# A change to a kernel

A Trainium2 kernel in raw Bass. Each change is traced through the code before it is run; then its result is given, and at the end why.

## The inputs

From the reference program:

~~~python
D_MODEL = 1024
BATCH = 1
SEQ = 256
DEPTH = 2
CHUNK = 64
N_A_LAYERS = DEPTH // 2
N_B_LAYERS = DEPTH - N_A_LAYERS
GMLP_BLOCK = 128
GMLP_WIDTH = D_MODEL
GMLP_GROUPS = 8
GMLP_GROUP_DIM = GMLP_WIDTH // GMLP_GROUPS
N_HEADS = 16
HEAD_DIM = D_MODEL // N_HEADS
LEFT_CHUNKS = 8
BAND = (LEFT_CHUNKS + 1) * CHUNK
PAD = LEFT_CHUNKS * CHUNK
REL_CLIP = 128
REL_SIZE = 2 * REL_CLIP + 1
D_FF = ((8 * D_MODEL // 3 + 127) // 128) * 128
CONV_WIDTH = 3
EPS = 1e-6
NEG_INF = -1e30
PLE_DIM = 256
SB_HEADS = 8
SB_HEAD_DIM = 64
SB_WIDTH = SB_HEADS * SB_HEAD_DIM
RW_HEADS = 8
RW_HEAD_DIM = 64
RW_WIDTH = RW_HEADS * RW_HEAD_DIM
RW_DECAY_LORA = 64
RW_AAA_LORA = 64
RW_GATE_LORA = 160
RW_GN_EPS = 64e-5
RW_IN = 3 * RW_WIDTH + RW_DECAY_LORA + RW_AAA_LORA + RW_GATE_LORA
HYB_IN = 3 * SB_WIDTH + RW_IN
HYB_OUT = SB_WIDTH + RW_WIDTH
MLA_HEADS = 16
MLA_NOPE = 64
MLA_ROPE = 32
MLA_V = 64
MLA_Q_RANK = 384
MLA_KV_RANK = 256
MLA_DOWN = MLA_Q_RANK + MLA_KV_RANK + MLA_ROPE
def setup_inputs(seed=0):
    out = dict(first_inputs(seed))
    for name, value in second_inputs(seed + 1).items():
        if name != "x":
            out[name + "_2"] = value
    return out
def setup_inputs(seed=0):
    import zlib
    import numpy as np
    out = dict(_drawn_inputs(seed))
    spreads = {}
    factors = {'a_v_norm_g': 5.007,
     'a_b_s': 7.592,
     'kv_norm_g': 8.0,
     'b_norm_g': 8.0,
     'f_conv_b': 5.26,
     'ffn_conv_b_2': 8.0,
     'ple_gate_norm_2': 5.866,
     'rw_a0_2': 4.227,
     'rw_k_k_2': 2.999,
     'rw_ln_w_2': 3.168,
     'rw_ln_b_2': 8.0,
     'mla_q_norm_2': 8.0,
     'mla_kv_norm_2': 5.198}
    for name, (base, spread) in spreads.items():
        noise = np.random.default_rng([zlib.crc32(name.encode()), seed]).standard_normal(out[name].shape)
        drawn = base * np.exp(spread * noise) if base else spread * noise
        out[name] = __import__('jax').numpy.asarray(drawn.astype(out[name].dtype))
    for name, factor in factors.items():
        out[name] = (out[name] * factor).astype(out[name].dtype)
    return out
~~~

## The kernel

This version passes the check below. Parts that the changes do not touch are left out, as marked.

~~~python
from contextlib import ExitStack
import numpy as np
import concourse.bass as bass
from concourse import mybir
F32 = mybir.dt.float32
F32R = mybir.dt.float32r
I32 = mybir.dt.int32
ALU = mybir.AluOpType
ACT = mybir.ActivationFunctionType
AX_X = mybir.AxisListType.X
P = 128
T = 256
# ... lines 13 to 25 left out
RBLK = 4
# ... lines 27 to 39 left out
_VECS = [("a_norm", 8), ("a_vnorm", 8), ("kv_norm", 8), ("b_norm", 8), ("f_norm0", 8), ("f_norm1", 8),
# ... lines 41 to 44 left out
         ("rw_mu", 15), ("rw_a0", 4), ("rw_kk", 4), ("rw_ka", 4), ("rw_rk", 4), ("rw_lnw", 4), ("rw_lnb", 4),
# ... lines 46 to 51 left out
OUT_GATED, OUT_FF0, OUT_KV, OUT_Q, OUT_FF1, OUT_HY, OUT_FF2, OUT_PL0, OUT_FF3, OUT_PL1 = range(10)
N_GM, N_FF0, N_AT, N_FF1, N_HY, N_FF2, N_PL0, N_ML, N_FF3, N_PL1, N_FIN2 = range(11)
EARLY = {N_GM: ("a_norm", 4), N_FF0: ("f_norm0", 2), N_AT: ("kv_norm", 3), N_FF1: ("f_norm1", 2), N_HY: ("at_norm0", 3),
         N_FF2: ("ff_norm0", 2), N_ML: ("at_norm1", 3), N_FF3: ("ff_norm1", 2)}
# ... lines 56 to 62 stand in the diff
GATE_BANK = (4, 6, 7, 5)
K_BANK, V_BANK, O_BANK = (3, 7, 0, 1, 2, 3, 7, 0), (1, 2, 3, 7), (0, 1, 6, 7)
UNITS = ((0, 1), (1, 2), (2, 4), (4, 6), (6, 8))
BESIDE = 8
# ... lines 67 to 91 left out
def build(nc, stream, x_t, vecs, wst, bsp, rel, hyc, w0, lora, mlc, pos, p_t, out):
    with ExitStack() as ctx:
        def sem(name):
            return ctx.enter_context(nc.semaphore(name))
        def sb(name, shape, dt=F32, where=ctx):
            return where.enter_context(nc.sbuf_tensor(name, shape, dt))
# ... lines 98 to 110 left out
        with ExitStack() as ph:
            xt = sb("xt", [P, KD, T], where=ph)
# ... lines 113 to 150 left out
            xt_flat = xt[:].rearrange("p k t -> p (k t)")
# ... lines 152 to 161 left out
            with ExitStack() as f:
# ... lines 163 to 165 left out
                pend = sb("pend", [P, RBLK, NRCH], where=f)
                om_mu = sb("om_mu", [P, 15], where=f)
                fin_rs = sb("fin_rs", [P, T], where=f)
                slot = [sb(f"slot{i}", [P, RBLK, T], where=f) for i in range(12)]
        with ExitStack() as f:
            lora_w = sb("lora_w", [P, 4, 512], where=f)
            slot += [sb(f"slot{i}", [P, RBLK, T], where=f) for i in range(12, 16)]
        w0b, wlal = w0_wlal[:, 0:512], w0_wlal[:, 512:768]
        sb_l = [xB_late[:, 768 * i:768 * i + 768].rearrange("p (i n) -> p i n", i=2) for i in range(2)]
        sb_ls = [t.rearrange("p (i n) -> p i n", i=2) for t in (
            w0_wlal[:], lora_w[:, 0:2].rearrange("p k n -> p (k n)")[:, 0:768])]
        sb_q, sb_k, sb_v = slot[7], slot[10], slot[11][:].rearrange("p b t -> p (b t)").rearrange("p (a n) -> p a n", a=2)
        h_after, h_tri, h_sum, h_mean = [hcon[:, P * i:P * i + P] for i in range(4)]
        h_cum = hcon[:, 4 * P:6 * P]
        m_d, m_dt, m_ot, m_strict, m_incl = [hcon[:, 6 * P + 64 * i:6 * P + 64 * i + 64] for i in range(5)]
        ps = ctx.enter_context(nc.psum_tensor("ps", [P, 8, 512], F32))
        eye, ones = eye_ones[:, 0:P], eye_ones[:, P:2 * P]
        def half(bank, h):
            return ps[:, bank, T * h:T * h + T]
        def col(name, j=0, n=1):
            return vec[:, VC[name] + j:VC[name] + j + n]
        def dcol(name, j, off):
            if isinstance(j, int):
                return col(name, off + j)
# ... lines 190 to 206 left out
        sq_made = sem("sq_made")
        ss_summed = sem("ss_summed")
        sq_added = sem("sq_added")
# ... lines 210 to 217 stand in the diff
        raw_hi = sem("raw_hi")
        raw_lo = sem("raw_lo")
        raw_scaled = sem("raw_scaled")
# ... lines 221 to 236 left out
        hy_landed, lora_landed = sem("hy_landed"), sem("lora_landed")
        hy_evac, hy_lin, hy_mixed = sem("hy_evac"), sem("hy_lin"), sem("hy_mixed")
# ... lines 239 to 241 left out
        (mu_ready, lora_in, w_proj, a_proj, w_arg, w_sig, a_sig, cum_made, decay_made, kk_made, kk_sq, kk_ss, kk_max,
         kk_rn, rk_made, rk_sum, factors, imdt_made, bonus_made) = [sem(n) for n in (
             "mu_ready", "lora_in", "w_proj", "a_proj", "w_arg", "w_sig", "a_sig", "cum_made", "decay_made", "kk_made",
# ... lines 245 to 267 left out
        def mixed_block(j):
            if j < 3:
                return gl[:, j - 1, :] if j else wlal
# ... lines 271 to 277 stand in the diff
            return xB if n in (N_FF1, N_HY, N_ML) else xA
        def flat(i):
            return slot[i][:].rearrange("p b t -> p (b t)")
        class Own:
            def __init__(self, eng, s):
                self.eng, self.s, self.n = eng, s, 0
            def mark(self, ins):
                ins.then_inc(self.s, 1)
                self.n += 1
                return self.n
            def wait(self, n=None):
                self.eng.wait_ge(self.s, self.n if n is None else n)
        class Chunk:
            def __init__(self, first, it=None):
                self.first, self.it, self.slot = first, it, first % RING
            def count(self, more):
                return self.first + more if self.it is None else self.it * RING + (self.first + more)
            def landed(self):
                n = 16 * (self.first // RING + 1)
                return n if self.it is None else self.it * 16 + n
            def ahead(self):
                if self.it is None and self.first + AHEAD >= NCH:
                    return None
                return Chunk(self.first + AHEAD, self.it)
# ... lines 302 to 312 left out
        def _(sp):
# ... lines 314 to 341 left out
            for b in range(4):
                sp.wait_ge(xt_made, FINAL_XT + b + 1)
                sp.dma_start(out[:, 2 * b:2 * b + 2], xt[:, 2 * b:2 * b + 2]).then_inc(stored, 16)
            sp.wait_ge(stored, 64)
        @block.gpsimd
        def _(pool):
            def add_squares(n):
                pool.wait_ge(sq_made, 4 * n + 2)
                nc.gpsimd.tensor_tensor(xt[:, 0:2, :], xt[:, 0:2, :], xt[:, 2:4, :], ALU.add).then_inc(sq_added, 1)
                if n in FOLDED:
                    pool.wait_ge(sq_made, 4 * n + 3)
                    pool.wait_ge(sq_added, ADDED_BY[n] + 1)
                    nc.gpsimd.tensor_tensor(xt[:, 0:2, :], xt[:, 0:2, :], xt[:, 4:6, :], ALU.add).then_inc(sq_added, 1)
            nc.gpsimd.memset(wsT[:, 0, :], 0.0).then_inc(cleared, 1)
            add_squares(N_GM)
            pool.wait_ge(sq_added, ADDED_BY[N_GM] + 2)
# ... lines 358 to 361 left out
            pool.wait_ge(h_updated, 8)
            pool.dma_start(at_bias[:], rel).then_inc(bias_landed, 16)
            pool.wait_ge(sq_added, ADDED_BY[N_AT] + 2)
# ... lines 365 to 370 stand in the diff
            pool.wait_ge(x_lo_made, 5 * (OUT_HY + 1))
            pool.dma_start(lora_w[:], lora).then_inc(lora_landed, 16)
            add_squares(N_FF2)
# ... lines 374 to 386 left out
        def _(act):
            own = Own(act, act_own)
            def split_hi(c):
                if c is None:
                    return
                act.wait_ge(raw_landed[c.slot], c.landed())
                at_least(act, chunk_used, c.count(1 - RING))
                nc.scalar.activation(w_hi[c.slot][:], raw[c.slot][:], ACT.Copy).then_inc(hi_made, 1)
            def inverse_root(dst, sums, width, made):
                own.mark(nc.scalar.activation(dst, sums, ACT.Ln, bias=col("eps"), scale=1.0 / width))
                own.wait()
                nc.scalar.activation(dst, dst, ACT.Exp, scale=-0.5).then_inc(made, 1)
            def round_early(n, b):
                for k in (2 * b, 2 * b + 1):
                    last = nc.scalar.activation(early_tile(n)[:, k, 0, :], hT[:, k, :], ACT.Copy,
                                                scale=col(EARLY[n][0], k))
                last.then_inc(raw_hi, 1)
            def square(n, b, preload=True):
# ... lines 405 to 409 left out
                nc.scalar.activation(xt[:, 2 * b:2 * b + 2, :], hT[:, 2 * b:2 * b + 2, :],
                                     ACT.Square).then_inc(sq_made, 1)
# ... lines 412 to 415 left out
            def root_norm(n):
                act.wait_ge(ss_summed, n + 1)
                inverse_root(rs[:], half(4, 0), D, rs_made)
            def round_unit(o, dst, u):
                lo, hi = UNITS[u]
                act.wait_ge(xt_made, 8 * o + hi)
                nc.scalar.activation(dst[:, lo:hi, 0, :], xt[:, lo:hi, :], ACT.Copy).then_inc(x_hi_made, 1)
# ... lines 423 to 433 left out
            def ffn(f, n):
                c0, base, both = C0[f"up{f}"], PAIRS * f, f < 2
                goff = KF if both else 0
                def linear(acc, bank, q, off):
                    for b in range(2):
                        j = 2 * q + b if isinstance(q, int) else q * 2 + b
                        last = nc.scalar.activation(acc[:, b, :], half(bank, b), ACT.Identity,
                                                    bias=dcol(f"cb{f}", j, off),
# ... lines 442 to 450 left out
                def pair(q, par, cu, cg, first=False, second=False):
# ... lines 452 to 454 left out
                    elif not first:
# ... lines 456 to 530 left out
            def square_x(b):
                nc.scalar.activation(xt[:, 2 * b:2 * b + 2, :], hT[:, 2 * b:2 * b + 2, :], ACT.Square).then_inc(sq_made, 1)
# ... lines 533 to 542 left out
            own.wait()
# ... lines 544 to 547 left out
            own.wait()
# ... lines 549 to 587 left out
            def qkv_copy(g):
# ... lines 589 to 592 left out
                elif g < 8:
# ... lines 594 to 648 left out
            for b in range(4):
                square(N_HY, b)
                for k in (2 * b, 2 * b + 1):
                    last = nc.scalar.activation(slot[2 + k // 4][:, k % 4, :], hT[:, k, :], ACT.Square, scale=col("fin1", k))
                last.then_inc(fin_sq, 1)
            split_hi(Chunk(c0).ahead())
            act.wait_ge(ss_summed, N_HY + 1)
            inverse_root(fin_rs[:], half(4, 0), D, fin_made)
            act.wait_ge(fin_mean, 1)
            inverse_root(rs[:], rs[:], 1, rs_made)
            split_hi(Chunk(c0 + 1).ahead())
            round_x(OUT_HY, xA)
            def log_parts(u):
# ... lines 662 to 665 left out
                own.mark(nc.scalar.activation(buf, z, ACT.Abs))
                own.wait()
                own.mark(nc.scalar.activation(buf, buf, ACT.Exp, scale=-1.0))
                own.wait()
                nc.scalar.activation(buf, buf, ACT.Ln, bias=1.0).then_inc(stick_made, 1)
            def weights(u):
                act.wait_ge(arg_made, u + 1)
                nc.scalar.activation(sb_ls[u % 2][:], sb_ls[u % 2][:], ACT.Exp).then_inc(w_made, 1)
            def round_sb(u):
# ... lines 675 to 681 stand in the diff
                act.wait_ge(chunk_used, c0 + g + 1)
                if g < EARLY[N_HY][1]:
                    act.wait_ge(raw_scaled, SCALED_AT[N_HY] + g + 1)
                two = ps[:, hy_bank(g), :].rearrange("p (b t) -> p b t", b=2)
                if g < 8:
                    for b in range(2 if g < 7 else 1):
                        last = nc.scalar.activation(mixed_block(2 * g + b), half(hy_bank(g), b), ACT.Copy,
                                                    scale=om_mu[:, 2 * g + b:2 * g + b + 1])
                    last.then_inc(hy_lin, 1)
                elif g in (8, 10):
                    nc.scalar.activation(sb_q[:, g - 8:g - 6, :], two, ACT.Copy, scale=0.125).then_inc(hy_evac, 1)
                elif g in (9, 11):
# ... lines 694 to 715 stand in the diff
                nc.scalar.activation(flat(3)[:, 512 * t:512 * t + 512], flat(3)[:, 512 * t:512 * t + 512],
# ... lines 717 to 741 stand in the diff
            log_parts(0)
            hy_copy(10)
            log_parts(1)
            hy_copy(11)
# ... lines 746 to 749 left out
            hy_copy(12)
# ... lines 751 to 753 left out
            hy_copy(13)
# ... lines 755 to 788 left out
            for b in range(2):
                act.wait_ge(y_var, b + 1)
                own.mark(nc.scalar.activation(slot[14][:, 2 * b:2 * b + 2, :],
                                              ps[:, b, :].rearrange("p (b t) -> p b t", b=2), ACT.Ln,
                                              bias=col("gn_eps")))
                own.wait()
# ... lines 795 to 812 left out
            def ple(i):
# ... lines 814 to 827 left out
                for g in range(4):
# ... lines 829 to 831 left out
                    elif i:
                        square(n + 1, 2, preload=False)
                        act.wait_ge(gate_half, 1)
                        nc.scalar.activation(pl_sg[1][:, 0, :], half(5, 0), ACT.Sigmoid).then_inc(g_on, 1)
                        act.wait_ge(chunk_used, c.count(1))
                        nc.scalar.activation(pl_sg[1][:, 1, :], half(1, 0), ACT.Sigmoid).then_inc(g_on, 1)
# ... lines 838 to 842 left out
                    nc.scalar.activation(pl_sg[g % 2][:], ps[:, GATE_BANK[g], :].rearrange("p (b t) -> p b t", b=2),
                                         ACT.Sigmoid).then_inc(g_on, 1)
# ... lines 845 to 856 left out
            def latent(s):
# ... lines 858 to 860 left out
                nc.scalar.activation(xt[:, b:b + n, :], two, ACT.Square).then_inc(c_evac, 1)
                for k, h in ((((2, 0),), (), ((0, 0), (1, 1)))[s]):
                    nc.scalar.activation(xA[:, k, 0, :], half(s, h), ACT.Copy, scale=col("q_norm", k)).then_inc(lq_hi, 1)
                if s < 2:
                    nc.scalar.activation(xA[:, 3 + s, 0, :], half(s, 1 - s), ACT.Copy,
                                         scale=col("c_norm", s)).then_inc(kv_hi, 1)
            def latent_roots():
# ... lines 868 to 870 left out
                own.wait()
# ... lines 872 to 941 left out
        def _(dve):
            own = Own(dve, dve_own)
            def link(ins):
                own.mark(ins)
                own.wait()
            def split_lo(c):
                if c is None:
                    return
                dve.wait_ge(hi_made, c.count(1))
                nc.vector.tensor_tensor(w_lo[c.slot][:], raw[c.slot][:], w_hi[c.slot][:].bitcast(F32),
                                        ALU.subtract).then_inc(lo_made, 1)
            def root(n):
                dve.wait_ge(rs_made, n + 1)
            def fold_squares(n):
                dve.wait_ge(sq_made, 4 * n + 4)
                dve.wait_ge(sq_added, ADDED_BY[n] + 2)
                nc.vector.tensor_tensor(xt[:, 6:8, :], xt[:, 6:8, :], xt[:, 0:2, :], ALU.add).then_inc(sq_folded, 1)
# ... lines 959 to 1002 left out
            def scale_early(n, i, c, bank):
                dve.wait_ge(chunk_used, c + 1)
                two = ps[:, bank, :].rearrange("p (b t) -> p b t", b=2)
                nc.vector.tensor_tensor(two, two, rs[:].unsqueeze(1).broadcast_to([P, 2, T]),
                                        ALU.mult).then_inc(raw_scaled, 1)
            def add_quarter(b, bank):
                nc.vector.tensor_tensor(hT[:, 2 * b:2 * b + 2, :], hT[:, 2 * b:2 * b + 2, :],
                                        ps[:, bank, :].rearrange("p (b t) -> p b t", b=2),
                                        ALU.add).then_inc(h_updated, 1)
# ... lines 1012 to 1021 left out
            def ffn(f, n):
# ... lines 1023 to 1027 left out
                def convolve(acc, bank, q, off, nth):
                    for b in range(2):
                        j = q * 2 + b
                        nc.vector.scalar_tensor_tensor(out=acc[:, b, 2:T], in0=half(bank, b)[:, 0:T - 2],
                                                       scalar=dcol(f"cw{f}", j, off), in1=acc[:, b, 2:T],
                                                       op0=ALU.mult, op1=ALU.add).then_inc(tap_done, 1)
                    for b in range(2):
                        j = q * 2 + b
                        dve.wait_ge(tap_done, q * taps + (tap0 + nth + b + 1))
                        last = nc.vector.scalar_tensor_tensor(out=acc[:, b, 1:T], in0=half(bank, b)[:, 0:T - 1],
                                                              scalar=dcol(f"cw{f}", j, off + nblk),
                                                              in1=acc[:, b, 1:T], op0=ALU.mult, op1=ALU.add)
# ... lines 1040 to 1056 left out
                def pair(q, par, cu, cg, first=False, second=False):
                    product_first = second and f == 2
                    if first:
                        for i in range(2):
                            scale_early(n, i, c0 + i, i)
                    elif product_first:
# ... lines 1063 to 1098 left out
                for b in range(4):
                    if b < 3:
                        dve.wait_ge(down_bank, 3 * f + b + 1)
                    else:
                        dve.wait_ge(chunk_used, d0 + PAIRS)
                    add_quarter(b, 4 + b)
                    if n + 1 in EARLY and b:
# ... lines 1106 to 1125 stand in the diff
                    split_lo(Chunk(C0["at_k"]).ahead())
            def biased_max(a, m, bias, sign, by=None):
                dve.wait_ge(scored, KD * a + m + 1)
                if m >= 3:
                    dve.wait_ge(prob_turned, KD * a + m - 2)
                pr, st = probs[a][m % 3], stats[a]
                for i in range(2):
                    for t, (lo, hi) in enumerate(((0, P), (P, 384))):
                        n = 4 * m + 2 * i + t
                        last = nc.vector.tensor_tensor_reduce(pr[:, i, lo:hi], ps[:, 4 + i, lo:hi], bias(i, t), sign, 3e38,
                                                              ALU.add, ALU.min, st[:, 0, n:n + 1])
# ... lines 1137 to 1179 left out
            for g in range(2):
                scale_early(N_GM, g, g, g)
            for g in range(2):
                split_lo(Chunk(g + 1).ahead())
            def v_sums(g):
                dve.wait_ge(gm_evac, g + 3)
                for t in range(2):
                    own.mark(nc.vector.tensor_tensor_reduce(
                        gm_junk[:], vnat[:, t, T * g:T * g + T], vnat[:, t, T * g:T * g + T], 1.0, 0.0, ALU.mult,
                        ALU.add, gm_sum[:, 4 * t + g:4 * t + g + 1]))
                    own.wait()
# ... lines 1191 to 1194 left out
            nc.vector.tensor_reduce(gm_rs[:, 2:4], gm_sum[:].rearrange("p (t g) -> p t g", t=2), AX_X,
                                    ALU.add).then_inc(gm_sums, 1)
            dve.wait_ge(gm_std, 1)
            nc.vector.tensor_scalar(vnat[:, 0, :], vnat[:, 0, :], gm_rs[:, 0:1], None, ALU.mult).then_inc(gm_scaled, 1)
            scale_early(N_GM, 2, 6, 2)
            for k in range(KD):
                if k == 6:
                    scale_early(N_GM, 3, 7, 3)
# ... lines 1203 to 1208 left out
                xk = xt[:, k, :].rearrange("p (n i) -> p n i", n=2)
                link(nc.vector.scalar_tensor_tensor(
                    out=xk, in0=half(4 + k // 2, k % 2).rearrange("p (n i) -> p n i", n=2), scalar=col("a_vnorm", k),
# ... lines 1212 to 1214 left out
                nc.vector.tensor_tensor(xt[:, k, :], xt[:, k, :], uT[:, k, :], ALU.mult).then_inc(xt_made, 1)
# ... lines 1216 to 1229 left out
            scale_early(N_AT, 0, C0["at_k"], 0)
            scale_early(N_AT, 1, C0["at_k"] + 1, 1)
            split_lo(Chunk(C0["at_k"] + 1).ahead())
            scale_early(N_AT, 2, C0["at_k"] + 2, 2)
# ... lines 1234 to 1273 left out
            link(nc.vector.tensor_tensor(col("at_norm0", 0, KD), col("fin1", 0, KD), col("at_norm0", 0, KD), ALU.mult))
            ffn(1, N_FF1)
            c0 = C0["hy"]
            dve.wait_ge(fin_made, 1)
            link(nc.vector.scalar_tensor_tensor(out=rs[:], in0=half(4, 1), scalar=1.0 / D, in1=fin_rs[:], op0=ALU.mult,
                                                op1=ALU.mult))
            nc.vector.tensor_tensor(rs[:], rs[:], fin_rs[:], ALU.mult).then_inc(fin_mean, 1)
            split_lo(Chunk(c0).ahead())
            nc.vector.tensor_scalar(om_mu[:], col("rw_mu", 0, 15), -1.0, 1.0, ALU.mult, ALU.add).then_inc(mu_ready, 1)
            root(N_HY)
# ... lines 1284 to 1298 left out
            def add_after(u):
                dve.wait_ge(after_made, u + 1)
                nc.vector.tensor_tensor(sb_ls[u % 2][:], sb_ls[u % 2][:],
                                        ps[:, 4 + 2 * (u % 2):6 + 2 * (u % 2), 0:384], ALU.add).then_inc(arg_made, 1)
# ... lines 1303 to 1309 left out
            def shift(g):
                dve.wait_ge(hy_lin, g + 1)
                for b in range(2 if g < 7 else 1):
                    dst = mixed_block(2 * g + b)
                    last = nc.vector.scalar_tensor_tensor(out=dst[:, 1:T], in0=half(hy_bank(g), b)[:, 0:T - 1],
# ... lines 1315 to 1346 stand in the diff
            for b in range(RBLK):
                own.mark(nc.vector.tensor_scalar(slot[9][:, b, :], slot[4][:, b, :], -1.0, col("rw_ka", b),
                                                 ALU.add, ALU.mult))
# ... lines 1350 to 1355 stand in the diff
                                                      scalar=col("rw_rk", b), in1=slot[1][:, b, :], op0=ALU.mult,
                                                      op1=ALU.mult)
# ... lines 1358 to 1369 stand in the diff
            nc.vector.tensor_copy(pend[:], slot[5][:].rearrange("p b (c t) -> p b c t", c=NRCH)[:, :, :, RCH - 1]).then_inc(factors, 1)
            split_lo(Chunk(c0 + 8).ahead())
            dve.wait_ge(hy_mixed, 8)
# ... lines 1373 to 1401 left out
            def with_eye(i, dst, factor):
                for b in range(2):
                    dve.wait_ge(mat_done, 2 * MADE_AT.get(i, i) + b + 1)
                    nc.vector.scalar_tensor_tensor(out=part(dst, b), in0=halves(i, b), scalar=float(factor),
                                                   in1=wide(eye64), op0=ALU.mult, op1=ALU.add).then_inc(mat_dve, 1)
# ... lines 1407 to 1418 left out
            for b in range(2):
                nc.vector.scalar_tensor_tensor(out=part(11, b), in0=part(10, b), scalar=-1.0, in1=wide(eye64),
                                               op0=ALU.mult, op1=ALU.add).then_inc(imdt_made, 1)
            with_eye(8, 2, 1)
            for k in range(KD):
                nc.vector.scalar_tensor_tensor(out=hT[:, k, :], in0=hT[:, k, :], scalar=col("fin1", k), in1=fin_rs[:],
                                               op0=ALU.mult, op1=ALU.mult).then_inc(fin_scaled, 1)
# ... lines 1426 to 1432 left out
            states = [flat(10)[:, 256 * i:256 * i + 256].rearrange("p (b i) -> p b i", b=RBLK) for i in range(3)]
            small = lambda bank: ps[:, bank, 0:256].rearrange("p (b i) -> p b i", b=RBLK)
            uall = slot[11][:].rearrange("p c (b i) -> p c b i", b=RBLK)
            for c in range(NRCH):
# ... lines 1437 to 1442 left out
                if 1 <= c < 3:
                    dve.wait_ge(g_out, c)
                    for k in (2 * c - 2, 2 * c - 1):
                        nc.vector.scalar_tensor_tensor(out=slot[9][:, k, :], in0=slot[9][:, k, :], scalar=col("rw_lnb", k),
                                                       in1=slot[4][:, k, :], op0=ALU.add, op1=ALU.mult).then_inc(bonus_made, 1)
# ... lines 1448 to 1450 left out
                fade = pend[:, :, c:c + 1].broadcast_to([P, RBLK, 64])
# ... lines 1452 to 1466 left out
            for b in range(2):
                own.wait()
# ... lines 1469 to 1471 left out
                nc.vector.tensor_tensor(y, y, slot[9][:, 2 * b:2 * b + 2, :], ALU.add).then_inc(ro_made, 1)
# ... lines 1473 to 1477 left out
            for g in range(4):
# ... lines 1479 to 1481 left out
                if g == 0:
                    dve.wait_ge(fin_scaled, KD)
# ... lines 1484 to 1495 left out
            def gate_tail(n):
                for b in range(2):
# ... lines 1498 to 1500 left out
                    nc.vector.tensor_tensor(xt[:, 6 + b, :], hT[:, 6 + b, :], hT[:, 6 + b, :], ALU.mult).then_inc(tail_sq, 1)
                    gained(6 + b)
            def ple(i):
# ... lines 1504 to 1507 left out
                for evacs, to, by in ((2, 0, 2), (4, 4, 6), (4, 4, 0)):
                    dve.wait_ge(e_evac, 4 * i + evacs)
                    if by == 0:
                        own.wait()
# ... lines 1512 to 1522 left out
                own.wait()
                for g in range(4):
# ... lines 1525 to 1532 left out
                    nc.vector.tensor_tensor(hT[:, 2 * g:2 * g + 2, :], hT[:, 2 * g:2 * g + 2, :], pl_sg[g % 2][:],
                                            ALU.add).then_inc(h_updated, 1)
# ... lines 1535 to 1644 left out
            own.wait()
# ... lines 1646 to 1650 left out
        def _(pe):
# ... lines 1652 to 1659 left out
            def plain(out, lhsT, rhs, start=True, stop=True):
                return nc.tensor.matmul(out, lhsT, rhs, start=start, stop=stop, skip_group_check=True)
# ... lines 1662 to 1666 left out
            def square_sums(n, quarters):
                for b in quarters:
                    if b == 0:
                        pe.wait_ge(sq_added, ADDED_BY[n] + 1)
                    elif b == 2:
                        pe.wait_ge(sq_made, 4 * n + 3)
# ... lines 1673 to 1681 left out
            def sum_folded(n):
                pe.wait_ge(sq_folded, FOLD_AT[n] + 1)
                plain(half(4, 0), ones, xt[:, 6, :], True, False)
                last = plain(half(4, 0), ones, xt[:, 7, :], False, True)
                if n == N_HY:
                    pe.wait_ge(fin_folded, 1)
# ... lines 1688 to 1797 left out
            def x_sums():
                pe.wait_ge(eye_landed, 16)
                sum_folded(N_GM)
                for t in range(2):
                    for k in (6, 7):
                        last = plain(ps[:, 5, t:t + 1], xt[:, k, P * t:P * t + P], ones[:, 0:1], k == 6 and t == 0, k == 7)
# ... lines 1804 to 1825 left out
            def scores(m):
# ... lines 1827 to 1829 left out
                rows2 = [slice(64 * i, 64 * i + 64) for i in range(2)]
# ... lines 1831 to 1880 left out
            wide_chunk(Chunk(C0["at_o"]), 4, xA, ready_o, {2: lambda: mixes(6, 7)})
            for g in range(1, 4):
                wide_chunk(Chunk(C0["at_o"] + g), 4 + g, xA)
# ... lines 1884 to 1894 stand in the diff
                    r = slice(64 * i, 64 * i + 64)
                    plain(ps[:, bank, 0:T], sb_k[r, u, 0:P], sb_q[r, u, :])
                    last = plain(ps[:, bank, T:384], sb_k[r, u, P:T], sb_q[r, u, P:T])
# ... lines 1898 to 1916 left out
            def head_sums(bank, src, mat_, signal, ready):
                for b in range(RBLK):
                    ready(b)
                    last = plain(half(bank + b // 2, b % 2), mat_, slot[src][:, b, :])
                    if b % 2:
                        last.then_inc(signal, 1)
            stick_in = {10: {2: lambda: stick_scores(0), 5: lambda: stick_scores(1)},
                        11: {5: lambda: stick_after(0)},
# ... lines 1925 to 1936 stand in the diff
                    continue
                elif g < EARLY[N_HY][1]:
                    wide_chunk(Chunk(c0 + g), hy_bank(g), early_tile(N_HY))
                elif g >= 12:
                    natural_chunk(Chunk(c0 + g), hy_bank(g), xA, None, stick_in[g])
# ... lines 1942 to 1966 stand in the diff
                    head_sums(6, 9, h_sum, rk_sum, lambda b: pe.wait_ge(rk_made, b // 2 + 1) if b % 2 == 0 else None)
            def tile(d, hf, p, c):
                return slot[d][64 * hf:64 * hf + 64, p, RCH * c:RCH * c + RCH]
            def product(i, lhs, rhs, needs, used=None):
                for b in range(2):
# ... lines 1972 to 1977 left out
                    elif i < BESIDE and 2 * i + b >= 3:
                        j, h = divmod(2 * i + b - 3, 2)
                        wait_mat(pe, j, EVACS.get(j, 1) * (h + 1))
                    for p in (2 * b, 2 * b + 1):
                        for c in range(NRCH):
                            at = ((p % 2) * NRCH + c) * RCH
                            for hf in range(2):
                                out = ps[64 * hf:64 * hf + 64, product_bank(i, b), at:at + RCH]
                                right = eye[64 * hf:64 * hf + 64, 64 * hf:64 * hf + 64] if rhs is None else tile(rhs, hf, p, c)
                                last = plain(out, tile(lhs, hf, p, c), right)
# ... lines 1988 to 2019 left out
            def each():
                for p in range(RBLK):
                    for hf in range(2):
                        yield p, slice(64 * hf, 64 * hf + 64), hf
            def state(i, p, s):
                return flat(10)[s, 256 * i + 64 * p:256 * i + 64 * p + 64]
# ... lines 2026 to 2031 left out
            def gate_rows(b):
                if b == 2:
                    pe.wait_ge(g_out, 1)
                for k in range(2):
                    last = plain(half(3, b % 2), lora_w[:, 2 + k, P * b:P * b + P], gl[:, k, :], k == 0, k == 1)
                if b % 2:
                    last.then_inc(g_proj, 1)
            def from_state(c):
                for p, s, hf in each():
                    last = plain(ps[s, 0, 64 * p:64 * p + 64], tile(12, hf, p, c), tile(6, hf, p, c), stop=c == 0)
                    if c:
                        last = plain(ps[s, 0, 64 * p:64 * p + 64], tile(8, hf, p, c), state((c - 1) % 2, p, s), start=False)
# ... lines 2044 to 2138 left out
            def latent_sums():
                pe.wait_ge(c_evac, 2)
                plain(half(5, 0), ones, xt[:, 3, :], True, False)
                plain(half(5, 0), ones, xt[:, 4, :], False, True).then_inc(c_ss, 1)
# ... lines 2143 to 2299 left out
    after = (i[:, None] > i[None, :])
# ... lines 2301 to 2392 left out
~~~

## The check

Each version is built for the chip and then run in the instruction-level simulator with its race detector on. The run must end, and the outputs must be finite and agree with the reference within bounds. A version can fail by a data race, a semaphore race, a deadlock, NaN or inf, wrong values, a read of memory that it has not written, or a refusal by the build. The simulator fills memory that was never written with NaN and refuses most reads of bytes that still belong to an earlier tile.

## Change 1, to the kernel above

~~~diff
--- before.py
+++ after.py
@@ -56,7 +56,7 @@
 EARLY_AT = {n: i for i, n in enumerate(EARLY)}
 SCALED_AT = {n: sum(c for m, (_, c) in EARLY.items() if m < n) for n in EARLY}
 FOLDED = tuple(range(N_FIN2))
-POOLED = {n: 0 if n == N_HY else 2 if n in FOLDED else 1 for n in range(11)}
+POOLED = {n: 2 if n in FOLDED else 1 for n in range(11)}
 ADDED_BY = {n: sum(POOLED[m] for m in range(n)) for n in range(11)}
 FOLD_AT = {n: i for i, n in enumerate(FOLDED)}
 FINAL_XT = 8 * 10
@@ -210,8 +210,8 @@
         sq_folded = sem("sq_folded")
         rs_made = sem("rs_made")
         gate_half, tail_sq = sem("gate_half"), sem("tail_sq")
-        fin_sq, fin_folded, fin_made, fin_mean, fin_scaled = [
-            sem(n) for n in ("fin_sq", "fin_folded", "fin_made", "fin_mean", "fin_scaled")]
+        fin_sq, fin_added, fin_folded, fin_made, fin_mean, fin_scaled = [
+            sem(n) for n in ("fin_sq", "fin_added", "fin_folded", "fin_made", "fin_mean", "fin_scaled")]
         xt_made = sem("xt_made")
         x_hi_made = sem("x_hi_made")
         x_lo_made = sem("x_lo_made")
@@ -271,7 +271,7 @@
             i, b = divmod(j - 3, 4)
             return slot[(1, 0, 2)[i]][:, b, :]
         def hy_bank(g):
-            return g if g < 4 else g % 2
+            return g if g < 4 else 4 + g % 2 if g < 10 else g % 2
         def product_bank(i, b):
             return (2 * i + b) % 3 if i < BESIDE else 2 * ((i + 2) % 4) + b
         def early_tile(n):
@@ -365,6 +365,16 @@
             pool.wait_ge(bias_landed, 16)
             nc.gpsimd.memset(at_bias[0:64, :, 192:256], NEG).then_inc(bias_ready, 1)
             add_squares(N_FF1)
+            pool.wait_ge(sq_made, 4 * N_HY + 2)
+            nc.gpsimd.tensor_tensor(xt[:, 0:2, :], xt[:, 0:2, :], xt[:, 2:4, :], ALU.add).then_inc(sq_added, 1)
+            pool.wait_ge(fin_sq, 2)
+            nc.gpsimd.tensor_tensor(slot[2][:, 0:2, :], slot[2][:, 0:2, :], slot[2][:, 2:4, :], ALU.add).then_inc(fin_added, 1)
+            pool.wait_ge(sq_made, 4 * N_HY + 3)
+            pool.wait_ge(sq_added, ADDED_BY[N_HY] + 1)
+            nc.gpsimd.tensor_tensor(xt[:, 0:2, :], xt[:, 0:2, :], xt[:, 4:6, :], ALU.add).then_inc(sq_added, 1)
+            pool.wait_ge(fin_sq, 3)
+            pool.wait_ge(fin_added, 1)
+            nc.gpsimd.tensor_tensor(slot[2][:, 0:2, :], slot[2][:, 0:2, :], slot[3][:, 0:2, :], ALU.add).then_inc(fin_added, 1)
             pool.wait_ge(h_updated, 16)
             pool.dma_start(hcon[:], hyc[:, 2 * P:]).then_inc(hy_landed, 16)
             pool.dma_start(w0b, bass.AP(w0.tensor, 0, [[0, P], [1, 512]])).then_inc(hy_landed, 16)
@@ -675,7 +685,7 @@
                 act.wait_ge(sb_mixed, u + 1)
                 nc.scalar.activation(xB[:, u, 0, :], half(3, u % 2), ACT.Copy).then_inc(sb_hi, 1)
             def decay(dst, i, sign):
-                cums = ps[:, 2:6, :].rearrange("p b (t i n) -> p b t i n", t=2, i=2)
+                cums = ps[:, 0:4, :].rearrange("p b (t i n) -> p b t i n", t=2, i=2)
                 nc.scalar.activation(slot[dst][:].rearrange("p b (t n) -> p b t n", t=2), cums[:, :, :, i, :], ACT.Exp,
                                      scale=sign).then_inc(decay_made, 1)
             def hy_copy(g):
@@ -694,22 +704,22 @@
                     nc.scalar.activation(sb_k[:, g - 9:g - 7, :], two, ACT.Copy).then_inc(hy_evac, 1)
                 else:
                     nc.scalar.activation(sb_v[:, :, T * (g - 12):T * (g - 11)], two, ACT.Copy).then_inc(hy_evac, 1)
+            split_hi(Chunk(c0 + 2).ahead())
             act.wait_ge(mu_ready, 1)
-            hy_copy(0)
-            hy_copy(1)
-            split_hi(Chunk(c0 + 2).ahead())
-            hy_copy(2)
+            for g in range(3):
+                hy_copy(g)
+            split_hi(Chunk(c0 + 3).ahead())
+            hy_copy(3)
             nc.scalar.preload_act_table_set("sigmoid_and_others")
             act.wait_ge(hy_mixed, 1)
             nc.scalar.activation(wlal[0:64, :], wlal[0:64, :], ACT.Tanh).then_inc(lora_in, 1)
             act.wait_ge(hy_mixed, 2)
             nc.scalar.activation(gl[:], gl[:], ACT.Sigmoid).then_inc(lora_in, 1)
-            split_hi(Chunk(c0 + 3).ahead())
-            hy_copy(3)
             split_hi(Chunk(c0 + 4).ahead())
             act.wait_ge(kk_made, 1)
             nc.scalar.activation(slot[9][:], slot[8][:], ACT.Square).then_inc(kk_sq, 1)
             hy_copy(4)
+            hy_copy(5)
             split_hi(Chunk(c0 + 5).ahead())
             for t in range(2):
                 act.wait_ge(w_arg, t + 1)
@@ -717,25 +727,24 @@
                                      ACT.Sigmoid).then_inc(w_sig, 1)
             act.wait_ge(a_proj, 2)
             for b in range(RBLK):
-                last = nc.scalar.activation(slot[4][:, b, :], half(4 + b // 2, b % 2), ACT.Sigmoid, bias=col("rw_a0", b))
+                last = nc.scalar.activation(slot[4][:, b, :], half(b // 2, b % 2), ACT.Sigmoid, bias=col("rw_a0", b))
             last.then_inc(a_sig, 1)
             nc.scalar.preload_act_table_set("natural_log_exp_and_others")
             act.wait_ge(kk_max, 2)
             own.mark(nc.scalar.activation(slot[9][:], slot[9][:], ACT.Ln, scale=65536.0))
             own.wait()
             nc.scalar.activation(slot[9][:], slot[9][:], ACT.Exp, scale=-0.5, bias=col("ln256")).then_inc(kk_rn, 1)
-            hy_copy(5)
             split_hi(Chunk(c0 + 6).ahead())
+            hy_copy(6)
             act.wait_ge(cum_made, 1)
             decay(5, 1, 1.0)
             decay(6, 0, -1.0)
-            hy_copy(6)
+            hy_copy(7)
             split_hi(Chunk(c0 + 7).ahead())
-            hy_copy(7)
-            split_hi(Chunk(c0 + 8).ahead())
             act.wait_ge(factors, 1)
             decay(5, 0, 1.0)
             hy_copy(8)
+            split_hi(Chunk(c0 + 8).ahead())
             split_hi(Chunk(c0 + 9).ahead())
             hy_copy(9)
             split_hi(Chunk(c0 + 10).ahead())
@@ -1106,20 +1115,12 @@
                         rest_early(n + 1, b - 1)
                 if n + 1 in EARLY:
                     rest_early(n + 1, 3)
-                if n + 1 in FOLDED and n + 1 != N_HY:
+                if n + 1 in FOLDED:
                     fold_squares(n + 1)
                 if n + 1 == N_HY:
-                    for b in (0, 4):
-                        dve.wait_ge(sq_made, 4 * N_HY + b // 2 + 2)
-                        own.mark(nc.vector.tensor_tensor(xt[:, b + 2:b + 4, :], xt[:, b + 2:b + 4, :], xt[:, b:b + 2, :],
-                                                         ALU.add))
-                    own.wait()
-                    nc.vector.tensor_tensor(xt[:, 6:8, :], xt[:, 6:8, :], xt[:, 2:4, :], ALU.add).then_inc(sq_folded, 1)
                     dve.wait_ge(fin_sq, 4)
-                    for i in (2, 3):
-                        own.mark(nc.vector.tensor_tensor(slot[i][:, 0:2, :], slot[i][:, 0:2, :], slot[i][:, 2:4, :], ALU.add))
-                    own.wait()
-                    nc.vector.tensor_tensor(slot[2][:, 0:2, :], slot[2][:, 0:2, :], slot[3][:, 0:2, :],
+                    dve.wait_ge(fin_added, 2)
+                    nc.vector.tensor_tensor(slot[2][:, 0:2, :], slot[2][:, 0:2, :], slot[3][:, 2:4, :],
                                             ALU.add).then_inc(fin_folded, 1)
                 split_lo(Chunk(d0 + PAIRS - 1).ahead())
                 if n + 1 == N_AT:
@@ -1315,32 +1316,29 @@
                                                           scalar=col("rw_mu", 2 * g + b), in1=dst[:, 1:T],
                                                           op0=ALU.mult, op1=ALU.add)
                 last.then_inc(hy_mixed, 1)
-            dve.wait_ge(hy_landed, 32)
-            scale_early(N_HY, 0, c0, 0)
-            scale_early(N_HY, 1, c0 + 1, 1)
-            shift(0)
-            shift(1)
-            scale_early(N_HY, 2, c0 + 2, 2)
-            shift(2)
+            for g in range(3):
+                scale_early(N_HY, g, c0 + g, g)
             split_lo(Chunk(c0 + 2).ahead())
-            shift(3)
+            for g in range(4):
+                shift(g)
             dve.wait_ge(hy_mixed, 4)
             for b in range(RBLK):
                 last = nc.vector.tensor_scalar(slot[8][:, b, :], slot[1][:, b, :], col("rw_kk", b), None, ALU.mult)
             last.then_inc(kk_made, 1)
             split_lo(Chunk(c0 + 3).ahead())
             shift(4)
+            split_lo(Chunk(c0 + 4).ahead())
+            dve.wait_ge(hy_landed, 32)
             for t in range(2):
                 dve.wait_ge(w_proj, t + 1)
                 nc.vector.tensor_tensor(flat(3)[:, 512 * t:512 * t + 512], ps[:, 2 + t, :], w0b, ALU.add).then_inc(w_arg, 1)
-            split_lo(Chunk(c0 + 4).ahead())
+            shift(5)
             for b in range(2):
                 dve.wait_ge(kk_ss, b + 1)
                 nc.vector.tensor_scalar(slot[9][:, 2 * b:2 * b + 2, :],
                                         ps[:, 6 + b, :].rearrange("p (b t) -> p b t", b=2), 1e-24, None,
                                         ALU.max).then_inc(kk_max, 1)
             split_lo(Chunk(c0 + 5).ahead())
-            shift(5)
             dve.wait_ge(kk_rn, 1)
             link(nc.vector.tensor_tensor(slot[8][:], slot[8][:], slot[9][:], ALU.mult))
             dve.wait_ge(a_sig, 1)
@@ -1350,6 +1348,7 @@
             own.wait()
             link(nc.vector.scalar_tensor_tensor(out=slot[1][:], in0=slot[9][:], scalar=1.0, in1=slot[1][:],
                                                 op0=ALU.add, op1=ALU.mult))
+            shift(6)
             dve.wait_ge(hy_mixed, 6)
             for b in range(RBLK):
                 last = nc.vector.scalar_tensor_tensor(out=slot[9][:, b, :], in0=slot[0][:, b, :],
@@ -1358,12 +1357,11 @@
                 if b % 2:
                     last.then_inc(rk_made, 1)
             split_lo(Chunk(c0 + 6).ahead())
-            shift(6)
+            shift(7)
             link(nc.vector.tensor_tensor(slot[4][:], slot[4][:], slot[8][:], ALU.mult))
             dve.wait_ge(decay_made, 2)
             for dst, by in ((8, 5), (4, 6), (1, 6)):
                 nc.vector.tensor_tensor(slot[dst][:], slot[dst][:], slot[by][:], ALU.mult).then_inc(factors, 1)
-            shift(7)
             split_lo(Chunk(c0 + 7).ahead())
             dve.wait_ge(decay_made, 3)
             nc.vector.tensor_tensor(slot[0][:], slot[0][:], slot[5][:], ALU.mult).then_inc(factors, 1)
@@ -1884,11 +1882,9 @@
             ffn(1, N_FF1, OUT_FF1, xA)
             def stick_scores(u):
                 pe.wait_ge(hy_evac, 2 if u < 2 else 4)
-                if u == 0:
-                    pe.wait_ge(decay_made, 3)
-                elif u == 1:
+                if u == 1:
                     pe.wait_ge(bonus_made, 2)
-                else:
+                elif u > 1:
                     pe.wait_ge(arg_made, u - 1)
                 for i in range(2):
                     bank = 4 + 2 * (u % 2) + i
@@ -1925,12 +1921,14 @@
                         12: {1: lambda: stick_after(1), 3: lambda: stick_scores(2), 6: lambda: stick_scores(3)},
                         13: {2: lambda: stick_mix(0), 5: lambda: stick_mix(1)}}
             for g in range(14):
-                if 4 <= g < 6:
-                    pe.wait_ge(hy_mixed, g - 3)
+                if g == 4:
+                    pe.wait_ge(rs_made, N_HY + 1)
                 elif 6 <= g < 10:
                     pe.wait_ge(hy_mixed, g - 1)
                 elif g >= 10:
                     pe.wait_ge(hy_evac, g - 9)
+                if g == 10:
+                    pe.wait_ge(decay_made, 3)
                 if g == 0:
                     early_pair(N_HY, Chunk(c0), Chunk(c0 + 1), 6)
                 elif g == 1:
@@ -1942,25 +1940,30 @@
                 else:
                     wide_chunk(Chunk(c0 + g), hy_bank(g), xA, x_ready(OUT_HY) if g == EARLY[N_HY][1] else None,
                                stick_in.get(g, {}), blocks=1 if g == 7 else 2)
-                if g == 4:
+                if g == 5:
                     pe.wait_ge(lora_landed, 16)
                     pe.wait_ge(lora_in, 1)
                     pe.wait_ge(hy_mixed, 4)
-                    for t in range(2):
-                        plain(ps[:, 2 + t, :], wlal[:, P * t:P * t + P], lora_w[:, 0, :]).then_inc(w_proj, 1)
                     for b in range(RBLK):
-                        last = plain(half(4 + b // 2, b % 2), lora_w[:, 1, P * b:P * b + P], wlal)
-                        if b % 2:
-                            last.then_inc(a_proj, 1)
+                        t, h = divmod(b, 2)
+                        w_last = plain(half(2 + t, h), wlal[0:64, P * t:P * t + P], lora_w[0:64, 0, T * h:T * h + T])
+                        a_last = plain(half(b // 2, b % 2), lora_w[64:128, 1, P * b:P * b + P], wlal[64:128, :])
+                        if h:
+                            w_last.then_inc(w_proj, 1)
+                            a_last.then_inc(a_proj, 1)
                     pe.wait_ge(kk_sq, 1)
                     pe.wait_ge(hy_landed, 32)
                     head_sums(6, 9, h_sum, kk_ss, lambda b: None)
-                elif g == 5:
+                elif g == 6:
                     pe.wait_ge(w_sig, 2)
                     pe.wait_ge(a_sig, 1)
                     for t in range(2):
                         for b in range(RBLK):
-                            last = plain(half(2 + b, t), flat(3)[:, 512 * t + P * b:512 * t + P * b + P], h_cum)
+                            for hf in range(2):
+                                r, d = slice(64 * hf, 64 * hf + 64), (b + hf) % RBLK
+                                last = plain(half(d, t).rearrange("p (i n) -> p i n", i=2)[:, :, r],
+                                             flat(3)[r, 512 * t + P * d:512 * t + P * d + P],
+                                             h_cum[r].rearrange("p (i n) -> p i n", i=2)[:, :, r])
                     last.then_inc(cum_made, 1)
                 elif g == 8:
                     pe.wait_ge(kk_max, 2)
~~~

### Trace

1. The diff, hunk by hunk.
- `POOLED[N_HY]` goes 0→2; `ADDED_BY` rises by 2 for later norms.
- New semaphore `fin_added`.
- `hy_bank`: g=4..9 move from banks 0/1 to 4/5.
- Pool gains four adds: two on `xt[:,0:2]`, two on `slot[2][:,0:2]`.
- `decay` reads banks 0:4 instead of 2:6.
- ACT: `split_hi` and `hy_copy` reordered; the `a` sigmoid reads banks 0, 1.
- DVE `ffn`: `fold_squares(N_HY)` replaces the hand fold; the last add reads `slot[3][:,2:4]`.
- DVE: three `scale_early` first, `hy_landed` wait moved down, `shift(5)`, `shift(6)`, `shift(7)` earlier.
- PE `stick_scores(0)` loses `decay_made 3`; g=10 gains it; g=4 waits `rs_made`.
- PE: LoRA projections move to g=5 with 64-row operands; cumulative sums move to g=6, split by `hf`, banks 0..3.

2. Pool folds. `fin_sq` rises once per b: b=0 writes `slot[2][:,0:2]`, b=1 `slot[2][:,2:4]`, b=2 `slot[3][:,0:2]`, b=3 `slot[3][:,2:4]`. The first pool add waits `fin_sq 2`; the second waits `fin_sq 3` and `fin_added 1`, which also orders the two GpSimd instructions. DVE adds the fourth quarter after `fin_sq 4` and `fin_added 2`. All eight blocks are summed once. The `xt` adds give two `sq_added` increments, matching `POOLED`=2 and the `ADDED_BY[n] + 2` wait in `fold_squares`. All operands are SBUF, legal for GpSimd. The removed DVE block's `sq_made` waits are replaced by `4 * n + 4` in `fold_squares`.

3. Later writers of those bytes. `w_arg` writes `flat(3)` on DVE after its `fin_added 2` wait. `hy_copy(5)` writes j=10, 11, that is `slot[0][:,3]` and `slot[2][:,0]`; ACT has passed `ss_summed N_HY+1` and `fin_mean`, which follow PE's read of `slot[2]` after `fin_folded`. Ordered.

4. Banks 4/5 for the chunks. Is bank 4 still being read at g=4? ACT reads `half(4,0)` for `fin_rs`, DVE reads `half(4,1)` before `fin_mean`, and `rs_made` reaches N_HY+1 only after `fin_mean`; PE waits for that. Bank 5 was last read by `add_quarter(1, 5)`, upstream of the squares. Reuse: g=6 (bank 4) waits `hy_mixed 5` = `shift(4)`; g=7 (bank 5) waits 6 = `shift(5)`; g=8 waits 7 = `shift(6)`; g=9 waits 8 = `shift(7)`. Each shift follows its `hy_copy` through `hy_lin`. `stick_scores(0)` writes banks 4, 5 after `hy_evac 2`, the copies of g=8 and g=9. Every reuse has its wait.

5. Banks 0..3. The projections at g=5 wait `hy_mixed 4`, so shifts 0..3 have left these banks. The cumulative sums wait `w_sig 2` (after DVE's `w_arg` reads of banks 2, 3) and `a_sig 1` (banks 0, 1). g=10 writes bank 0 after `decay_made 3`, and g=11 (bank 1) comes after that same wait on PE's queue. The dropped wait in `stick_scores(0)` is no longer needed, since `decay` does not read banks 4, 5.

6. LoRA projections by hand. b=0: w→`half(2,0)` from rows 0:64, a→`half(0,0)` from rows 64:128. b=1: banks 2 and 0. b=2, 3: banks 3 and 1. Banks 2, 3 see only row tile 0; banks 0, 1 only row tile 64. `w_proj 1` fires after both halves of bank 2; DVE then reads bank 2 while PE writes 0, 1, 3. `lhsT` and `rhs` start on the same partition in each matmul. The value is unchanged if the other halves of `lora_w[:,0]` and `lora_w[:,1]` are zero; the host packing is left out.

7. Deadlock? `AHEAD` and `RING` are left out; the chain is followed for any `AHEAD` ≥ 1 with `AHEAD` < `RING`, so `split_hi(Chunk(c0+k).ahead())` needs at most `chunk_used` c0+k. ACT: `kk_sq` precedes `hy_copy(4)` and `hy_copy(5)`, then `w_arg`. DVE: `shift(4)`, `split_lo` for k=4, then `w_proj`, given by PE after chunk 5. `shift(5)` needs `hy_copy(5)`, already issued before `w_arg`. `kk_max` follows `kk_ss` (g=5), then `split_lo` k=5. `shift(6)` needs `hy_copy(6)`, after `kk_rn`, needing chunk 6, needing `hy_mixed 5`. `cum_made` needs `w_sig`, `a_sig`, both earlier on ACT. `shift(7)` needs `hy_copy(7)`, which precedes ACT's `factors 1` wait. `decay_made 3` follows `factors 1`, and g=10 follows it. No cycle appears.

8. Moved `hy_landed` wait. It now stands just before the read of `w0b`. The instructions ahead of it touch `wlal` (columns 512:768 of `w0_wlal`, against 0:512), `gl`, slots 0, 1, 8 and the weight ring, none of them DMA targets. DVE neighbours: `shift(6)` and `shift(7)` write `slot[2]` blocks 1..3, unused by the adjacent adds on slots 1, 9, 4, 8.

9. Cumulative sums, values. For each (d, t), hf=0 writes columns 0:64 and 128:192 of the half, hf=1 columns 64:128 and 192:256. Over b=0..3, `d = (b + hf) % RBLK` covers each bank once per hf, so all bytes `decay` reads are written. Each matmul has start=True and overwrites, so cleared bits do no harm. The result equals the old one if `h_cum` is block-diagonal in 64-token chunks, as the 64-wide chunk tiles suggest; its construction is only partly printed.

10. Cumulative sums, banks. Issue sequence for t=0 as (row tile, bank): (0,0), (64,1), (0,1), (64,2), (0,2), (64,3), (0,3), (64,0); t=1 begins (0,0). Inside one b the banks differ. Across b they do not: (64, bank 1) is followed at once by (0, bank 1), likewise banks 2 and 3, and bank 0 at the t boundary. `lhsT` has 128 columns, so every output spans all 128 partitions, all four quadrants. No semaphore lies among the 16 matmuls; only the last increments `cum_made`. The Trainium skill, "TensorE: Matmul & The Clock Gate", states that matmuls in different row groups start a few nanoseconds apart and run concurrently. The Trainium skill, "PSUM — Partial Sum Buffer", states that two TensorE writes from different row tiles of one tiling mode into one bank and quadrant collide, and that software must order them. Disjoint columns are no defence, as collisions are by bank. In the printed `product` and `from_state` the two row tiles write different partitions, and `stick_scores` gives each its own bank; this loop does neither across b. Seven adjacent pairs conflict.

11. Weighing. Folds, bank reuse and the wait chains close on printed lines; the values rest on plausible zero padding. The one open fault is step 10: unordered writes from row tiles 0 and 64 into one bank, present in the instruction order on every schedule and first met at g=6 in bank 1. The doubt is whether the detector treats two matmuls on one queue with disjoint bytes as a conflict; if it takes queue order as sufficient, the run passes. The expected outcome is a reported PSUM bank conflict.

Verdict before the run: it fails with a data race (chance of passing: 42 in 100).

### Result

The version failed with a data race.

~~~text
PsumBankConflict: PSUM bank conflict (core 0): PE WRITE(ps) and the earlier PE WRITE(ps) both use PSUM bank 1, partitions 0-31, and nothing orders them: the earlier instruction is PE instruction #5018 and engine PE is only synchronized with PE instructions through #4964. PSUM collision: two Tensor Engine matmuls from different row tiles (stationary operands at SBUF partitions 64 and 0, tiling mode 64x128) write the same PSUM bank quadrant (partitions 0-127 and 0-127) without ordering. The PE array runs different row tiles of one tiling mode concurrently; on trn2 this is NRT error 1004 (PSUM_COLLISION) at 4 or more fp32 columns per matmul and silently wrong sums at 1-2 columns.
Prior Instruction I-8970 :  PE Matmult out=[dt.float32@ps_set+576:[[4096, 128], [128, 2], [1, 64]]] in=[dt.float32@hcon_set+74304:[[1152, 64], [128, 2], [1, 64]], dt.float32@slot3_set+65664:[[1024, 64], [1, 128]]] start_tensor_calc=True stop_tensor_calc=True tile_size=(64, 128) tile_position=(64, 0) 
Current Instruction I-8971 :  PE Matmult out=[dt.float32@ps_set+512:[[4096, 128], [128, 2], [1, 64]]] in=[dt.float32@hcon_set+512:[[1152, 64], [128, 2], [1, 64]], dt.float32@slot3_set+128:[[1024, 64], [1, 128]]] start_tensor_calc=True stop_tensor_calc=True tile_size=(64, 128) tile_position=(0, 0) 
~~~

## Trying a fix

Step 10 found this fault: #5018 (I-8970) is its row-tile-64 write to bank 1, and I-8971 the row-tile-0 write behind it. A repair can keep row tiles on different banks between completion waits. Two passes supply that and keep the split operands.

~~~diff
--- before.py
+++ after.py
@@ -737,5 +737,5 @@
             split_hi(Chunk(c0 + 6).ahead())
             hy_copy(6)
-            act.wait_ge(cum_made, 1)
+            act.wait_ge(cum_made, 2)
             decay(5, 1, 1.0)
             decay(6, 0, -1.0)
@@ -1958,12 +1958,15 @@
                     pe.wait_ge(w_sig, 2)
                     pe.wait_ge(a_sig, 1)
-                    for t in range(2):
-                        for b in range(RBLK):
-                            for hf in range(2):
-                                r, d = slice(64 * hf, 64 * hf + 64), (b + hf) % RBLK
-                                last = plain(half(d, t).rearrange("p (i n) -> p i n", i=2)[:, :, r],
-                                             flat(3)[r, 512 * t + P * d:512 * t + P * d + P],
-                                             h_cum[r].rearrange("p (i n) -> p i n", i=2)[:, :, r])
-                    last.then_inc(cum_made, 1)
+                    for cum_pass in range(2):
+                        if cum_pass:
+                            pe.wait_ge(cum_made, 1)
+                        for t in range(2):
+                            for b in range(2):
+                                for hf in range(2):
+                                    r, d = slice(64 * hf, 64 * hf + 64), 2 * ((cum_pass + hf) % 2) + b
+                                    last = plain(half(d, t).rearrange("p (i n) -> p i n", i=2)[:, :, r],
+                                                 flat(3)[r, 512 * t + P * d:512 * t + P * d + P],
+                                                 h_cum[r].rearrange("p (i n) -> p i n", i=2)[:, :, r])
+                        last.then_inc(cum_made, 1)
                 elif g == 8:
                     pe.wait_ge(kk_max, 2)
~~~

In the first pass row tile 0 writes banks 0 and 1 and row tile 64 banks 2 and 3; after `cum_made` reaches 1 they swap. Each `(d, t, hf)` still occurs once, and ACT waits for the second increment. The new risks are a waiter on `cum_made` in a left-out line and a later fault hidden by this stop, such as a wrong value from the halved operands. The printed waits close, so a pass is likely. Chance of passing: 86 in 100.

The patched version passed the check.

The run confirms that two passes with one wait order the row tiles, and that the halved operands give values within bounds in the simulator; the patched version was not run on a chip. The patch cures the fault and keeps the split. It gives up any overlap between the two passes: PE waits for the first with no other matmul between. That no left-out line waits on `cum_made` is a guess that the pass supports.

## Why change 1 failed

The deciding rule is in the message and in the Trainium skill, "PSUM — Partial Sum Buffer", which agree: different row tiles of one tiling mode may not write one bank and quadrant at once, and software must order them. Before the change each matmul of this loop used all 128 rows of `flat(3)`, so its writes never came from two row tiles.

A chip would be harmed too (not run): each matmul writes 128 fp32 columns, and the PSUM page gives error 1004 from 4.

The trace in hindsight. Step 10 decided it: its sequence names the reported pair, and seven adjacent pairs recounts as 3+1+3. The message settles step 11's doubt: queue order does not suffice across row tiles.

Step 8's "none of them DMA targets" is false: `split_lo` reads `raw`, whose landing `raw_landed` counts; it is only outside the `hy_landed` transfers. Step 8's "adjacent adds" all end in `ALU.mult`; the slots it names are right.

Steps 6 and 9 guessed at left-out host packing, and step 7 assumed `AHEAD` < `RING`. The patched version keeps those operands and that order of chunks and copies, and its pass bears out the values and the absence of a deadlock, in the simulator only; `AHEAD` and `RING` stay unseen.

To carry over. When a change splits matmuls into row tiles whose outputs share a partition quadrant, list (row tile, bank, quadrant) for the whole unrolled loop, across trips as well as within one. Two row tiles of one tiling mode writing one bank and quadrant need a wait or an explicit drain between them, even at disjoint columns.
